# A change to a kernel

A Trainium2 kernel in raw Bass. Each change is traced through the code before it is run; then its result is given, and at the end why.

## The inputs

From the reference program:

~~~python
D_MODEL = 1024
BATCH = 1
SEQ = 512
DEPTH = 1
MIX_WIDTH = D_MODEL
POOL_WIDTH = D_MODEL // 4
POOL_WINDOWS = (2, 4, 8, 16)
POOL_GROUP = POOL_WIDTH // len(POOL_WINDOWS)
HEAD_DIM = 64
ATTN_WIDTH = MIX_WIDTH - POOL_WIDTH
N_HEADS = ATTN_WIDTH // HEAD_DIM
DILATED_CONFIGS = ((128, 1), (512, 4), (2048, 16))
BLOCK = 128
ROPE_THETA = 10000.0
IN_WIDTH = POOL_WIDTH + 3 * ATTN_WIDTH
_FF_RAW = -(-8 * D_MODEL // 3)
D_FF = ((_FF_RAW + 255) // 256) * 256
EPS = 1e-6
CHUNK = 64
Q_BLOCK = 128
H_DIFF = 4
H_FOX = 6
H_CHUNK = 6
N_PREV_CHUNKS = 8
REL_CLIP = 128
D_FF_2 = 2816
CONV_WIDTH = 3
PLE_DIM = 256
NEG_INF = -1e30
W_DIFF = H_DIFF * HEAD_DIM
W_FOX = H_FOX * HEAD_DIM
W_CHUNK = H_CHUNK * HEAD_DIM
MIX_WIDTH_2 = W_DIFF + W_FOX + W_CHUNK
IN_SIZES = (W_DIFF,) * 5 + (W_FOX,) * 3 + (H_FOX,) + (W_CHUNK,) * 3
IN_COLS = sum(IN_SIZES)
IN_SPLITS = tuple(int(c) for c in np.cumsum(IN_SIZES)[:-1])
_drawn_inputs = setup_inputs
def setup_inputs(seed=0):
    out = dict(first_inputs(seed))
    for name, value in second_inputs(seed + 1).items():
        if name != "x":
            out[name + "_2"] = value
    return out
def setup_inputs(seed=0):
    import zlib
    import numpy as np
    out = dict(_drawn_inputs(seed))
    spreads = {}
    factors = {'qk_gain_2': 3.888,
     'lam_params_2': 8.0,
     'subln_gain_2': 5.3,
     'rel_bias_2': 8.0,
     'conv_b_2': 6.306,
     'ln_ple_2': 38.568,
     'ln_ffn_2': 3.699}
    for name, (base, spread) in spreads.items():
        noise = np.random.default_rng([zlib.crc32(name.encode()), seed]).standard_normal(out[name].shape)
        drawn = base * np.exp(spread * noise) if base else spread * noise
        out[name] = __import__('jax').numpy.asarray(drawn.astype(out[name].dtype))
    for name, factor in factors.items():
        out[name] = (out[name] * factor).astype(out[name].dtype)
    return out
~~~

## The kernel

This version passes the check below. Parts that the changes do not touch are left out, as marked.

~~~python
from contextlib import ExitStack
import numpy as np
import concourse.bass as bass
from concourse import mybir
P = 128
S = 512
T = S // P
D = 1024
KB = D // P
FF = 2816
MT = FF // P
HD = 64
EPS = 1e-6
ROOT = 1.0 / 32
CW = 256
# ... lines 16 to 19 left out
HALF = 256
# ... lines 21 to 33 left out
KH = KB // 2
# ... lines 35 to 41 left out
SEVEN = 7
WHOLE = 3
# ... lines 44 to 50 left out
def gate_pieces_done(q, k):
    return SEVEN * q + (k + 4)
# ... lines 53 to 103 left out
    slots, first = Slots({k for k, chunk in enumerate(chunks) if chunk[0] == "d"}), {}
    n = loads = 0
    for k, chunk in enumerate(chunks):
        first[k] = n
# ... lines 108 to 116 left out
        for half in range(1 if chunk[0] == "pool" else 2):
# ... lines 118 to 227 left out
def two_blocks_kernel(nc, A, out):
# ... lines 229 to 233 left out
    N_OUT, N_DOWN, N_UP = D // (RB * P), MT // RB, 2 * (MT // 2)
# ... lines 235 to 239 left out
    C_UP2 = C_OUT2 + N_OUT
# ... lines 241 to 321 left out
        first = (C_UP1, C_UP2)[b]
# ... lines 323 to 343 left out
        first = (9, 7, 4, 0)[t]
        return slice(first, first + t + 1)
    with ExitStack() as ctx:
        def sb(name, shape, dt=F32):
            return ctx.enter_context(nc.sbuf_tensor(name, shape, dt))
        def sem(name):
            return ctx.enter_context(nc.semaphore(name))
# ... lines 351 to 407 left out
        t_lo = [at(f"t_lo{i}", kib, [P, KH, HALF], F32R) for i, kib in enumerate((64, 72, 84))]
        t3_lo = at("t3_lo", 88, [P, KH, HALF], F32R)
        t4_hi = at("t4_hi", 98.5, [P, KH, HALF], F32R)
        t4_lo = [at(f"t4_lo{i}", kib, [P, KH // 2, HALF], F32R) for i, kib in enumerate((96, 106))]
        gate_p1, gate_p35, gate_p5 = (at(f"gate_p{n}", kib, [P, HALF]) for n, kib in ((1, 48), (35, 49), (5, 50)))
        mixT = at("mixT", 0, [P, KB, S])
        work = at("work", 16, [P, T, CW])
        vs = at("vs", 20, [P, 3, T, 2, P], F32R)
        out_hi = [[at(f"out_hi{b}{j}", kib, [P, RB, S], F32R) for j, kib in enumerate(((24, 58), (24, 20))[b])] for b in range(2)]
        out_lo = [[at(f"out_lo{b}{j}", kib, [P, RB, S], F32R) for j, kib in enumerate(((66, 62), (28, 36))[b])] for b in range(2)]
# ... lines 418 to 427 left out
        rope_part = at("rope_part", 44, [P, 2, CW])
        rope_cos = at("rope_cos", 46, [P, T, HD])
        rope_sin = at("rope_sin", 47, [P, T, HD])
        va = at("va", 32, [P, T, CW])
# ... lines 432 to 450 left out
        lo_done = sem("lo_done")
# ... lines 452 to 517 left out
        w_sums = sem("w_sums")
        piece_hi = sem("piece_hi")
        piece_lo = sem("piece_lo")
        part_done = sem("part_done")
# ... lines 522 to 528 stand in the diff
        gate_w_lo = sem("gate_w_lo")
        val_w_hi = sem("val_w_hi")
        val_w_lo = sem("val_w_lo")
        gate_part = sem("gate_part")
# ... lines 533 to 547 left out
        def gate_weights(slot):
            return [w[:, slot, :].rearrange("p (k n) -> p k n", k=KH) for w in (w_raw, w_hi, w_lo)]
        def gate_bank(c, t, at_, wide):
            return ps[:, 0 if c and at_ else 4 * c + t, at_:at_ + wide]
        def gate_pieces(j, t):
            return [(i, at_, wide, G_GATE + T * j + t + (1 if at_ == 0 else 2))
                    for i, (c, t2, at_, wide) in enumerate(GATE_PIECES) if j == 2 * c + 1 and t == t2]
        N_BLOCK = N_UP - 4
        EARLY, LATE = C_UP1 % 2, 1 - C_UP1 % 2
        PLACE = {"S1": (EARLY, 0), "A11": (EARLY, 1), "A12": (EARLY, 2), "S4": (EARLY, 3), "S2": (LATE, 0), "S3": (LATE, 1)}
        TOK1, TOK2 = slice(0, HALF), slice(HALF, S)
        def piece(w, name, e):
            slot, n = PLACE[name] if name != "A22" else (LATE, 2 + e)
            return w[:, slot, QUARTER * n:QUARTER * n + QUARTER].rearrange("p (k n) -> p k n", n=P)
        def block_of(name, e):
            m, half = int(name[1]) - 1, int(name[2]) - 1
            return by_cols((C_UP1 + e) % 2)[0][:, KH * half:KH * half + KH, P * m:P * m + P]
        def piece_source(name, e):
            return w_sum[int(name[1]) - 1][:, :, :] if name[0] == "S" else block_of(name, e)
        def tokens_of(h, half, tok):
            return h[:, KH * half:KH * half + KH, tok]
# ... lines 569 to 572 left out
        GATE_PLACE = {"S1": 0, "S2": 0, "S3": 0, "A11": 1, "A12": 2, "S4": 3, "A22": 3}
        GATE_SLOT, VAL_SLOT = C_UP2 % 2, 1 - C_UP2 % 2
# ... lines 575 to 577 left out
        def gate_block(name):
            m, half = int(name[1]) - 1, int(name[2]) - 1
            return by_cols(GATE_SLOT)[0][:, KH * half:KH * half + KH, P * m:P * m + P]
# ... lines 581 to 584 left out
        def gate_acc(name, e):
            return ps[:, {"A": 4 + e, "B": 6, "C": 7}[name], TOK1]
        def turned_sum2(n):
            return (t_hi[2][:, :, :], t3_lo[:, :, :]) if n == 3 else turned_sum(n)
        def val_quarter(q):
            return slice(QUARTER * q, QUARTER * q + QUARTER)
        def acc(name, e):
            return ps[:, {"A": 4, "B": 5, "C": 6}[name] - 4 * e, 0:HALF]
# ... lines 593 to 596 left out
        early_gate = act_gate[:, 1, TOK1]
# ... lines 598 to 611 left out
        def load_piece(mx, n, piece, pieces):
            k, kb0, kbs = mx.loads[n] if n < len(mx.loads) else (None, 0, 0)
            size = (kbs * width(mx.chunks[k]) if n < len(mx.loads) else CHUNK) // pieces
            return slice(size * piece, size * piece + size)
# ... lines 616 to 618 left out
        def value_columns(t):
            return ps[:, t, CW:CW + P].rearrange("p (h d) -> p h d", d=HD)
# ... lines 621 to 624 left out
        def head_rows(j):
            return slice(HD * j, HD * j + HD), slice(HD * (1 - j), HD * (1 - j) + HD)
# ... lines 627 to 641 left out
        def _(sp):
            def load(c, slot, src, rows=False, first=False):
                if not first:
                    sp.wait_ge(lo_done, 4 * (c - 1))
                dst = (by_rows if rows else by_cols)(slot)[0]
                sp.dma_start(dst, src).then_inc(raw_in[slot], 16)
            def cols(w, col):
                return w.rearrange("(k p) n -> p k n", p=P)[:, :, bass.ds(col, CW)]
            def rows(w):
                return w.rearrange("(j k p) n -> j p k n", p=P, k=RB)
            def row_chunks(w, c0, slots_free=((), ())):
                n = w.shape[0] // (RB * P)
                odd = n % 2
                for sem_, value in slots_free[0]:
                    sp.wait_ge(sem_, value)
                if odd:
                    load(c0, c0 % 2, rows(w)[0], rows=True)
                for sem_, value in slots_free[1]:
                    sp.wait_ge(sem_, value)
                with sp.Fori(0, n // 2) as i:
                    for s in range(2):
                        load(2 * i + (c0 + odd + s), (c0 + odd + s) % 2, rows(w)[2 * i + (odd + s)], rows=True)
            def out_chunks(w, c0, b):
                for j, c in enumerate(OUT_ORDER[b]):
                    load(c0 + j, (c0 + j) % 2, rows(w)[c], rows=True)
            def mixed_pairs(w, c0):
                for i in range(WHOLE):
                    load(c0 + 2 * i, c0 % 2, cols(w, CW * i))
# ... lines 670 to 681 stand in the diff
                for i in range(2):
                    for e, w in enumerate((gate, up)):
                        load(C_UP1 + 2 * i + e, (C_UP1 + e) % 2, cols(w, CW * i))
                for e, w in enumerate((gate, up)):
                    sp.wait_ge(lo_done, 4 * (C_UP1 + e + 3))
                    sp.dma_start(by_cols((C_UP1 + e) % 2)[0], cols(w, 2 * CW)).then_inc(raw_block[e], 16)
                with sp.Fori(1, N_BLOCK // 2) as i:
                    for e, w in enumerate((gate, up)):
                        sp.wait_ge(piece_lo, round_done(2 * i + (e - 2)))
                        sp.wait_ge(w_sums, 8 * i + (4 * e - 4))
                        sp.dma_start(by_cols((C_UP1 + e) % 2)[0], cols(w, CW * i + 2 * CW)).then_inc(raw_block[e], 16)
            def load_projection(mx, n):
# ... lines 694 to 696 left out
                if c >= 2:
                    sp.wait_ge(lo_done, 4 * (c - 1))
                at_ = 0
                for col, wide in columns(mx.chunks[k]):
                    sp.dma_start(dst[:, :, at_:at_ + wide], w[:, :, col:col + wide]).then_inc(raw_in[c % 2], 16)
                    at_ += wide
            def const(dst, src, **kw):
                sp.dma_start(dst, src, **kw).then_inc(const_in, 16)
            def bcast(a, n):
                return bass.AP(a.tensor, a.offset, [[0, P], [1, n]])
            for t in range(T):
                sp.dma_start(x[:, t, :], A["x"][0, P * t:P * t + P, :]).then_inc(x_in[t], 16)
# ... lines 709 to 715 left out
            for half in range(2):
                feat = slice(HD * half, HD * half + HD)
# ... lines 718 to 731 left out
            mixed_pairs(A["w_up_2"][0], C_UP2)
            row_chunks(A["w_down_2"][0], C_DOWN2, [[(gate_w_lo, gate_pieces_done(N_MIXED - 1, 3))], [(val_w_lo, 4 * N_MIXED)]])
            load(C_PP, C_PP % 2, rows(A["w_ple_proj_2"][0])[0], rows=True)
            w = A["w_ple_gate_2"][0].rearrange("(k p) n -> p k n", p=P)
            for j in range(GATE_LOADS):
                (c, half), slot = divmod(j, 2), (C_GATE + j) % 2
                sp.wait_ge(lo_done, 4 * (C_GATE + j - 1))
                sp.dma_start(gate_weights(slot)[0], w[:, KH * half:KH * half + KH, 512 * c:512 * c + 512])\
                    .then_inc(raw_in[slot], 16)
            o = out[0].rearrange("(t p) n -> t p n", p=P)
            for i, (c, t, at_, wide) in enumerate(GATE_PIECES):
                col = slice(512 * c + at_, 512 * c + at_ + wide)
                sp.wait_ge(final_done, i + 1)
                sp.dma_start(o[t, :, col], x[:, t, col]).then_inc(out_in_dram, 16)
            sp.wait_ge(out_in_dram, 16 * len(GATE_PIECES))
        @block.gpsimd
        def _(pool):
# ... lines 749 to 780 left out
            def weights_lo(mx, n, piece):
                c = mx.c0 + n
                lo_split[0] = 4 * c + piece + 1
                if piece == 0:
                    pool.wait_ge(lo_done, 4 * c)
                pool.wait_ge(hi_done, 4 * c + 2 * (piece // 2 + 1))
                q = load_piece(mx, n, piece, 4)
                pool.tensor_tensor(w_lo[:, c % 2, q], w_raw[:, c % 2, q], w_hi[:, c % 2, q].bitcast(F32), ALU.subtract)\
                    .then_inc(lo_done, 1)
            def mixer(mx):
                for s in mx.steps:
# ... lines 792 to 832 left out
                    elif kind in ("widen", "mean", "pool_d"):
# ... lines 834 to 846 left out
                        elif kind == "mean":
# ... lines 848 to 850 left out
                            pool.wait_ge(lo_done, lo_split[0])
# ... lines 852 to 854 left out
                        else:
                            pool.tensor_tensor(d, d, u, ALU.subtract).then_inc(pool_out, 1)
            def first_weights():
# ... lines 858 to 869 stand in the diff
                    ins = pool.tensor_tensor(t, t, more[1], ALU.add)
                    if len(less) > 1:
                        link(ins)
                        ins = pool.tensor_tensor(t, t, less[1], ALU.subtract)
                    ins.then_inc(t_sum2, 1)
# ... lines 875 to 881 stand in the diff
                pool.wait_ge(gate_w_sums, 4 * j + 1)
# ... lines 883 to 889 stand in the diff
                a11, a21, a12, a22 = (block_of(name, e) for name in ("A11", "A21", "A12", "A22"))
                def of_load(ins):
                    return ins.then_inc(w_sums, 1)
# ... lines 893 to 949 left out
            pool.wait_ge(products_done, G_OUT2 + T)
            pool.dma_start(conv_rows[:, 0:3, :], A["conv_w_2"][0].rearrange("j (m q) -> m j q", q=P))\
                .then_inc(conv_in, 16)
# ... lines 953 to 960 stand in the diff
            gain(6, gain_pre[:, :], "ln_ple_2")
            norm(4, False)
        @block.scalar
        def _(act):
            of_block = [0]
            def split_hi(c, slot, quarter, free):
# ... lines 967 to 971 left out
                q = slice(QUARTER * quarter, QUARTER * quarter + QUARTER)
# ... lines 973 to 1016 left out
            def mixer(mx):
                of_block[0] = mx.b
                for s in mx.steps:
# ... lines 1020 to 1022 left out
                    elif kind == "square":
# ... lines 1024 to 1027 left out
                        act.activation(work[:, t, :], ps[:, t, 0:CW], ACT.Square, scale=0.125).then_inc(sq_done, 1)
# ... lines 1029 to 1129 left out
            def block_swiglu():
                def hi(name, e):
                    act.activation(piece(w_hi, name, e), piece_source(name, e), ACT.Copy).then_inc(piece_hi, 1)
# ... lines 1133 to 1136 left out
                def begin():
# ... lines 1138 to 1155 left out
                    hi("S1", 0)
                    act.wait_ge(raw_block[0], 16)
                    hi("A11", 0)
                    hi("A12", 0)
                    act.wait_ge(w_sums, 3)
                    hi("S4", 0)
                    act.wait_ge(products_done, G_UP1 + 8)
                    hi("A22", 0)
# ... lines 1164 to 1167 left out
                    copy(p5, "B", 0)
                    act.wait_ge(w_sums, 5)
                    hi("S1", 1)
# ... lines 1171 to 1173 left out
                    hi("A11", 1)
# ... lines 1175 to 1177 left out
                    hi("A12", 1)
                    act.wait_ge(w_sums, 7)
                    act.wait_ge(part_done, 4)
                    copy(p35, "B", 0)
                    hi("S4", 1)
                    hi("A22", 1)
                def period(p, e, last=False):
# ... lines 1185 to 1188 left out
                    copy(p5, "B", 1 - e)
                    if last:
                        split_hi(C_DOWN1, C_DOWN1 % 2, 0, None)
                    else:
                        act.wait_ge(w_sums, 4 * p + 9)
                        hi("S1", e)
# ... lines 1195 to 1198 left out
                    else:
                        act.wait_ge(raw_block[e], raw_blocks(p + 2, e))
                        hi("A11", e)
# ... lines 1202 to 1210 left out
                    else:
                        hi("A12", e)
# ... lines 1213 to 1216 left out
                    copy(p35, "B", 1 - e)
                    if last:
                        split_hi(C_DOWN1, C_DOWN1 % 2, 3, None)
                    else:
                        act.wait_ge(w_sums, 4 * p + 11)
                        hi("S4", e)
# ... lines 1223 to 1225 left out
                    if not last:
                        hi("A22", e)
# ... lines 1228 to 1234 left out
            def conv_swiglu(c0, g0, hid0):
                def tap(dst, m, src, col, sem_):
                    act.activation(dst[:, m, :], src, ACT.Identity, bias=conv_cols[:, 3, bass.ds(col, 1)],
                                   scale=conv_cols[:, 2, bass.ds(col, 1)]).then_inc(sem_, 1)
                def silu(i, m):
                    act.wait_ge(gate_conv, 2 * i + (m + 1))
                    act.activation(act_gate[:, m, :], act_gate[:, m, :], ACT.Silu).then_inc(gate_silu, 1)
                def hi(name):
                    act.activation(gate_piece(w_hi, name), gate_source(name), ACT.Copy).then_inc(gate_w_hi, 1)
# ... lines 1244 to 1246 left out
                def turned_hi(n):
                    act.wait_ge(t_sum2, n)
                    act.activation(t4_hi[:, :, :] if n == 4 else turned_sum2(n)[0], t_sums[n - 1][:, :, :], ACT.Copy).then_inc(t_hi_done2, 1)
                def copy(dst, name, e):
                    act.activation(dst[:, :], gate_acc(name, e), ACT.Copy).then_inc(gate_copied, 1)
                def whole_pair(i):
# ... lines 1253 to 1261 left out
                            act.wait_ge(hid_done, 2 * i + (hid0 + m - 1))
                        tap(act_gate, m, ps[:, m, :], 2 * i + m, gate_tap)
                    if i < WHOLE - 1:
# ... lines 1265 to 1276 stand in the diff
                        silu(i, m)
                    if i:
                        turned_hi(2 * i - 1)
# ... lines 1280 to 1284 left out
                def mixed_pair(q, e, first=False, last=False):
                    i = q + WHOLE
                    if last:
                        first_rows_hi()
                    if not first:
                        act.wait_ge(gate_part, SEVEN * q)
                        act.activation(ps[:, 1, TOK1], gate_acc("A", 1 - e), ACT.Copy).then_inc(gate_rest, 1)
                        act.wait_ge(gate_w_sums, 4 * q + 3)
                        hi("S4")
                        for quarter in (2, 3):
                            val_hi(quarter)
                        second_tap(q - 1, i - 1)
                    act.wait_ge(gate_part, SEVEN * q + 1)
                    copy(gate_p5, "B", e)
                    act.wait_ge(gate_w_sums, 4 * q + 2)
# ... lines 1300 to 1310 stand in the diff
                    if first:
                        turned_hi(4)
                    act.wait_ge(gate_sum, 3 * q + 2)
                    act.wait_ge(hid_done, 2 * i + (hid0 - 1))
                    tap(act_gate, 0, ps[:, 0, :], 2 * i, gate_tap)
                    silu(i, 0)
                    act.wait_ge(val_part, 2 * q + 1)
                    tap(act_val, 0, ps[:, 2, :], 2 * i + MT, val_tap)
                    if last:
                        for quarter in range(3):
# ... lines 1321 to 1332 stand in the diff
                        act.wait_ge(raw_val, 16 * q + 32)
                        for quarter in (0, 1):
                            val_hi(quarter)
                def split_hi_after(c, quarter, parts):
# ... lines 1337 to 1343 left out
                for i in range(WHOLE):
                    whole_pair(i)
                act.wait_ge(products_done, g0 + 4 * WHOLE)
# ... lines 1347 to 1355 left out
                act.wait_ge(gate_part, SEVEN * q + 7)
                act.activation(ps[:, 1, TOK1], gate_acc("A", 1), ACT.Copy).then_inc(gate_rest, 1)
                second_tap(q, q + WHOLE)
                silu(q + WHOLE, 1)
# ... lines 1360 to 1378 left out
            norm(3, False, G_UP2 - T, [weights_hi(C_UP2, G_UP2 - T + 2), weights_hi(C_UP2 + 1, G_UP2)])
            conv_swiglu(C_UP2, G_UP2, MT)
# ... lines 1381 to 1400 left out
        def _(dve):
# ... lines 1402 to 1406 left out
            def split_lo(c, slot, quarter):
                dve.wait_ge(hi_done, 4 * c + (quarter + 1))
                q = slice(QUARTER * quarter, QUARTER * quarter + QUARTER)
                dve.tensor_tensor(w_lo[:, slot, q], w_raw[:, slot, q], w_hi[:, slot, q].bitcast(F32), ALU.subtract).then_inc(lo_done, 1)
# ... lines 1411 to 1453 left out
            def projection_lo(mx, n):
                def hook():
                    c = mx.c0 + n
                    for piece in range(2):
                        dve.wait_ge(hi_done, 4 * c + 2 * (piece + 1))
                        q = load_piece(mx, n, piece, 2)
                        dve.tensor_tensor(w_lo[:, c % 2, q], w_raw[:, c % 2, q], w_hi[:, c % 2, q].bitcast(F32),
                                          ALU.subtract).then_inc(lo_done, 2)
# ... lines 1462 to 1472 left out
            def rows_of_projection(mx, s):
# ... lines 1474 to 1494 left out
                elif kind == "dv":
                    dve.tensor_copy(va[:, t, :], bank[:, 0:CW]).then_inc(bank_read, 1)
# ... lines 1497 to 1654 left out
            def block_swiglu(st0):
                def lo(name, e, count):
                    dve.wait_ge(piece_hi, count)
                    dve.tensor_tensor(piece(w_lo, name, e), piece_source(name, e), piece(w_hi, name, e).bitcast(F32),
                                      ALU.subtract).then_inc(piece_lo, 1)
# ... lines 1660 to 1682 left out
                def begin():
# ... lines 1684 to 1696 left out
                    for n, name in enumerate(("S1", "A11", "A12", "S4")):
# ... lines 1698 to 1700 left out
                    lo("A22", 0, 5)
                    lo("S2", 0, 6)
                    lo("S1", 1, 7)
                    dve.wait_ge(part_done, 3)
                    dve.wait_ge(part_copied, copies_made(0, 2))
                    dve.tensor_tensor(gate_row[:, TOK1], p1[:, 0, :], acc("C", 0), ALU.add).then_inc(sum_done, 1)
                    lo("A11", 1, 8)
                    lo("S3", 0, 9)
                    lo("A12", 1, 10)
                    lo("S4", 1, 11)
                    lo("A22", 1, 12)
                def sums_to(p, e, m, tok):
                    return (late_gate if m else gate_row[:, tok]) if e == 0 else hid_row(p + (m + 3), tok)
                def period(p, e, last=False, low_turned=None):
                    dve.wait_ge(part_done, parts_done(p, 1))
                    dve.wait_ge(part_copied, copies_made(p, 3))
                    dve.tensor_tensor(sums_to(p, e, 0, TOK2), acc("A", e), p35[:, e, :], ALU.add).then_inc(sum_done, 1)
# ... lines 1718 to 1720 left out
                    else:
                        lo("S1", e, round_done(p + 2, 2))
# ... lines 1723 to 1726 left out
                    else:
                        lo("A11", e, round_done(p + 2, 3))
# ... lines 1729 to 1736 left out
                    dve.tensor_tensor(sums_to(p + 1, 1 - e, 0, TOK1), p1[:, 1 - e, :], acc("C", 1 - e), ALU.add)\
# ... lines 1738 to 1743 left out
                    else:
                        lo("A12", e, round_done(p + 2, 5))
                        lo("S4", e, round_done(p + 2, 6))
                    if e:
                        last_gated(p, e)
                    if not last:
                        lo("A22", e, round_done(p + 2, 7))
# ... lines 1751 to 1753 left out
                    dve.tensor_tensor(sums_to(p, e, 1, TOK2), acc("A", e), p5[:, e, :], ALU.add).then_inc(sum_done, 1)
                def gated(p):
                    row = hid_row(p + 3, slice(0, S))
# ... lines 1757 to 1764 left out
                def last_gated(p, e):
                    dve.wait_ge(part_done, parts_done(p, 7))
                    dve.tensor_tensor(hid_row(p + 4, TOK1), acc("A", e), early_gate, ALU.mult)\
# ... lines 1768 to 1777 left out
                dve.tensor_tensor(hid_row(p + 3, TOK2), acc("A", 1), p35[:, 1, :], ALU.add).then_inc(sum_done, 1)
                gated(p)
                dve.wait_ge(part_done, parts_done(p, 2))
                dve.tensor_tensor(hid_row(p + 4, TOK2), acc("A", 1), p5[:, 1, :], ALU.add).then_inc(sum_done, 1)
                late_gated(p).then_inc(late_gate_read, 1)
                dve.wait_ge(part_done, parts_done(p, 3))
                dve.tensor_tensor(hid_row(p + 4, TOK1), acc("A", 1), early_gate, ALU.mult).then_inc(hid_done, 1)
            def conv_swiglu(c0, g0, st0):
                def taps(dst, m, src, col, ready, count, chain0, done):
# ... lines 1787 to 1789 left out
                                             op0=ALU.mult, op1=ALU.add).then_inc(tap_chain, 1)
                    dve.wait_ge(tap_chain, chain0)
                    return dve.scalar_tensor_tensor(out=dst[:, m, 2:S], in0=src[:, 0:S - 2],
                                                    scalar=conv_cols[:, 0, bass.ds(col, 1)], in1=dst[:, m, 2:S],
# ... lines 1794 to 1801 stand in the diff
                        .then_inc(hid_done, 1)
                def lo(name, count):
                    dve.wait_ge(gate_w_hi, count)
                    dve.tensor_tensor(gate_piece(w_lo, name), gate_source(name), gate_piece(w_hi, name).bitcast(F32),
                                      ALU.subtract).then_inc(gate_w_lo, 1)
# ... lines 1807 to 1811 left out
                def turned_lo(n):
                    dve.wait_ge(t_hi_done2, n)
                    if n == 4:
                        for i, low in enumerate(t4_lo):
                            ks = slice(2 * i, 2 * i + 2)
                            ins = dve.tensor_tensor(low[:, :, :], t_sums[3][:, ks, :], t4_hi[:, ks, :].bitcast(F32), ALU.subtract)
                        ins.then_inc(t_lo_done2, 1)
                        return
                    hi, low = turned_sum2(n)
                    dve.tensor_tensor(low, t_sums[n - 1][:, :, :], hi.bitcast(F32), ALU.subtract).then_inc(t_lo_done2, 1)
                def whole_pair(i):
# ... lines 1823 to 1828 left out
                        dve.wait_ge(conv_cols_done, 1)
                    for m in range(2):
                        gate_taps(i, m, 6 * i + (m + 1))
                    if i < WHOLE - 1:
# ... lines 1833 to 1839 stand in the diff
                    for m in range(2):
                        gated_value(i, m, 6 * i + (2 * m + 3))
                    if i == 1:
                        turned_lo(2)
# ... lines 1844 to 1848 left out
                def mixed_pair(q, e, first=False, last=False):
                    i = q + WHOLE
                    if last:
                        first_rows_lo(st0)
                    if not first:
                        lo("S4", gate_pieces_done(q - 1, 7))
                        for quarter in (2, 3):
                            val_lo(q, quarter)
                    lo("S2", gate_pieces_done(q, 1))
# ... lines 1858 to 1866 stand in the diff
                    if first:
                        turned_lo(4)
                    gated_value(i, 0, 6 * i + 2)
                    add(ps[:, 1, TOK2], "A", e, gate_p5, SEVEN * q + 6, 3 * q + 1, 2 * i)
                    if last:
# ... lines 1872 to 1878 stand in the diff
                for i in range(WHOLE):
                    whole_pair(i)
                for quarter in range(4):
                    val_lo(0, quarter)
# ... lines 1883 to 1887 left out
                i = N_MIXED - 1 + WHOLE
                gate_taps(i, 1, 6 * i + 4)
                gated_value(i, 1, 6 * i + 5)
            def first_weights():
                dve.wait_ge(hi_done, 2)
                q = load_piece(mixers[0], 0, 0, 2)
                dve.tensor_tensor(w_lo[:, 0, q], w_raw[:, 0, q], w_hi[:, 0, q].bitcast(F32), ALU.subtract).then_inc(lo_done, 2)
# ... lines 1895 to 1897 left out
            dve.wait_ge(lo_done, 4 * (C_OUT1 + 2))
# ... lines 1899 to 1906 left out
            dve.wait_ge(lo_done, 4 * (C_OUT2 + 2))
            row_products((mixT, 1), N_OUT, C_OUT2, G_OUT2, N_OUT + N_DOWN, start=2)
            norm(3, False, G_UP2 - T, [weights_lo(C_UP2), weights_lo(C_UP2 + 1)])
            conv_swiglu(C_UP2, G_UP2, 2 * N_OUT + N_DOWN)
# ... lines 1911 to 1918 left out
            for j in range(GATE_LOADS):
                for t in range(T):
                    if j + 1 < GATE_LOADS:
                        split_lo(C_GATE + j + 1, (C_GATE + j + 1) % 2, t)
                    for i, at_, wide, _ in gate_pieces(j, t):
                        gate, col = sig[:, i % 2, 0:wide], slice(512 * (j // 2) + at_, 512 * (j // 2) + at_ + wide)
                        dve.wait_ge(pp_done, t + 1)
                        dve.wait_ge(sig_done, i + 1)
                        link(dve.tensor_tensor(gate, gate, pp[:, t, col], ALU.mult))
                        dve.tensor_tensor(x[:, t, col], x[:, t, col], gate, ALU.add).then_inc(final_done, 1)
        @block.tensor
        def _(pe):
            def products(out_, pairs, first=True, last=True):
                for n, (s_hi, s_lo, m_hi, m_lo) in enumerate(pairs):
# ... lines 1933 to 1953 left out
            def turned_projection(bank, m, slot):
                _, hi, lo = by_cols(slot)
                col = slice(P * m, P * m + P)
# ... lines 1957 to 1960 left out
            def own_bank(mx, s):
                if mx.returned[s]:
                    sem_, value = mx.returned[s]
                    pe.wait_ge(by_semaphore(sem_), value)
                return mx.bank[s]
            def first_product(mx, t, bank, hi, lo):
                tok = slice(P * t, P * t + P)
                pe.wait_ge(h_hi_done, t + 1)
                for w in (hi, lo):
                    for i in range(KH):
                        if t == 0 and w is lo:
                            pe.wait_ge(lo_done, i + 1)
# ... lines 1973 to 1976 left out
                for i in range(KH):
                    mm = pe.matmul(bank, h_lo[:, i, tok], hi[:, i, :], start=False, stop=False, skip_group_check=True)
                mm.then_inc(products_done, 1)
            def mixer(mx):
                for s in mx.steps:
                    kind, of = s[0], mx.cnt.of[s]
                    if kind == "proj":
# ... lines 1984 to 2006 left out
                        for i in range(KH):
                            if t == 0:
                                pe.wait_ge(lo_done, 4 * (mx.c0 + n) + i + 1)
# ... lines 2010 to 2012 left out
                    elif kind == "poolproj":
                        k, m, part = s[1:]
                        n = mx.load_at[k, 0]
                        if m == 0:
                            pe.wait_ge(lo_done, 4 * (mx.c0 + n) + part + 1)
# ... lines 2018 to 2026 left out
                    elif kind == "out":
# ... lines 2028 to 2034 left out
                        if t == 0:
                            pe.wait_ge(hi_done, 4 * (mx.c_out + j + 1))
                            pe.wait_ge(st_lo_done, mx.st0 + j + 1)
                            pe.wait_ge(lo_done, 4 * (mx.c_out + j + 1))
# ... lines 2039 to 2134 left out
            def row_products(n, c0, st0, b, start=0, order=range(T), bank_waits={}, between={}):
                def chunk(j, jslot, first=False):
                    pe.wait_ge(lo_done, 4 * j + 4 * (c0 + 1))
                    pe.wait_ge(st_lo_done, j + (st0 + 1))
                    js = jslot % 2
                    for t in (order if first else range(T)):
                        if first:
                            if t in between:
                                between[t]()
# ... lines 2144 to 2150 left out
                for late, t in LAST_TILES:
                    j = n - 2 + late
                    if t == 0:
                        pe.wait_ge(lo_done, 4 * (c0 + j + 1))
# ... lines 2155 to 2158 left out
            def up_products(c0, b, gate_read, gate0, hid0, small_turns=None):
                def of_half(which, m, half):
                    _, hi, lo = by_cols((c0 + which) % 2)
                    tok, col = slice(256 * half, 256 * half + 256), slice(P * m, P * m + P)
                    for q in range(4):
                        if m == 0 and half == 0:
                            pe.wait_ge(lo_done, 4 * (c0 + which) + q + 1)
# ... lines 2166 to 2169 left out
                def pair(i):
                    for which in range(2):
                        pe.wait_ge(lo_done, 8 * i + 4 * (c0 + which + 1))
# ... lines 2173 to 2191 left out
                for i in range(1, 2 if b == 1 else WHOLE):
                    pair(i)
            def part(bank, name, e, rows_hi, rows_lo, first, count):
                pe.wait_ge(piece_lo, count)
                hi, lo = piece(w_hi, name, e), piece(w_lo, name, e)
                products(bank, [(hi[:, k, :], lo[:, k, :], rows_hi[:, k, :], rows_lo[:, k, :]) for k in range(KH)],
                         first=first, last=True).then_inc(part_done, 1)
            def of_tokens(half, tok):
                return tokens_of(h_hi, half, tok), tokens_of(h_lo, half, tok)
            def block_period(p, e, first=False):
# ... lines 2202 to 2207 left out
                part(acc("B", 1 - e), "S1", 1 - e, *turned_sum(1), True, round_done(p + 1, 2))
# ... lines 2209 to 2212 left out
                part(acc("A", 1 - e), "A11", 1 - e, *of_tokens(0, TOK1), True, round_done(p + 1, 3))
# ... lines 2214 to 2217 left out
                part(acc("C", 1 - e), "A12", 1 - e, *of_tokens(1, TOK1), True, round_done(p + 1, 5))
                pe.wait_ge(part_copied, copies_made(p + 1, 1))
                part(acc("B", 1 - e), "S4", 1 - e, *of_tokens(1, TOK2), False, round_done(p + 1, 6))
# ... lines 2221 to 2223 left out
                part(acc("A", e), "A22", e, *turned_sum(4), False, round_done(p, 7))
            def block_products():
                pe.wait_ge(t_lo_done, 1)
                part(acc("B", 0), "S1", 0, *turned_sum(1), True, 1)
                part(acc("A", 0), "A11", 0, *of_tokens(0, TOK1), True, 2)
                part(acc("C", 0), "A12", 0, *of_tokens(1, TOK1), True, 3)
                pe.wait_ge(part_copied, copies_made(0, 1))
                part(acc("B", 0), "S4", 0, *of_tokens(1, TOK2), False, 4)
# ... lines 2232 to 2237 left out
            def gate_part_of(name, e, bank, rows_hi, rows_lo, first, count):
                pe.wait_ge(gate_w_lo, count)
                hi, lo = gate_piece(w_hi, name), gate_piece(w_lo, name)
                low = [t4_lo[k // 2][:, k % 2, :] if rows_lo is None else rows_lo[:, k, :] for k in range(KH)]
                products(gate_acc(bank, e), [(hi[:, k, :], lo[:, k, :], rows_hi[:, k, :], low[k]) for k in range(KH)],
                         first=first, last=True).then_inc(gate_part, 1)
            def mixed_pair(q, e, first=False, last=False):
                i = q + WHOLE
                if first:
# ... lines 2247 to 2256 stand in the diff
                if first:
                    pe.wait_ge(t_lo_done2, 2)
                pe.wait_ge(gate_copied, 3 * q + 2)
                gate_part_of("S2", e, "A", *turned_sum2(2), False, gate_pieces_done(q, 1))
# ... lines 2261 to 2266 left out
                gate_part_of("S3", e, "A", *turned_sum2(3), False, gate_pieces_done(q, 3))
                pe.wait_ge(hid_done, 2 * i + MT)
                _, hi, lo = by_cols(VAL_SLOT)
                for half in range(2):
                    mm = products(ps[:, 3, :], [(hi[:, k, P:CW], lo[:, k, P:CW], h_hi[:, k, :], h_lo[:, k, :])
                                                for k in range(KH * half, KH * half + KH)], first=half == 0, last=half == 1)
                    if half:
                        mm.then_inc(val_part, 1)
                    if half == (0 if last else 1):
# ... lines 2276 to 2278 left out
                        gate_part_of("A22", e, "A", t4_hi, None, False, gate_pieces_done(q, 2))
# ... lines 2280 to 2288 left out
            def last_p4():
                pe.wait_ge(sum_done, sums_read(N_BLOCK - 1, 2))
                part(acc("A", 1), "A22", 1, *turned_sum(4), False, round_done(N_BLOCK - 1, 7))
# ... lines 2292 to 2307 left out
            row_products(N_DOWN, C_DOWN1, N_OUT, 2, order=(2, 3, 1, 0),
                         bank_waits={2: [(gate_silu, MT)], 3: [(hid_done, MT - 1)], 1: [(late_gate_read, 1)],
                                     0: [(hid_done, MT)]}, between={3: last_p7, 1: last_p4})
            mixer(mixers[1])
            row_products(N_OUT, C_OUT2, N_OUT + N_DOWN, 3, start=2)
            up_products(C_UP2, 3, gate_conv, 0, MT, turn_small)
# ... lines 2314 to 2316 left out
            pe.wait_ge(lo_done, 4 * (C_PP + 1))
# ... lines 2318 to 2322 left out
            for j in range(GATE_LOADS):
                c, half = divmod(j, 2)
                _, hi, lo = gate_weights((C_GATE + j) % 2)
                for t in range(T):
                    if t == 0:
                        pe.wait_ge(lo_done, 4 * (C_GATE + j + 1))
                    if half == 0:
                        pe.wait_ge(pp_done, 2 * c + t // 2 + 1)
                    tok, pieces = slice(P * t, P * t + P), gate_pieces(2 * c + 1, t)
                    for i, at_, wide, _ in pieces:
                        col = slice(at_, at_ + wide)
                        if half == 0 and c and at_:
                            pe.wait_ge(sig_done, 1)
                        mm = products(gate_bank(c, t, at_, wide),
                                      [(h_hi[:, KH * half + k, tok], h_lo[:, KH * half + k, tok], hi[:, k, col], lo[:, k, col])
                                       for k in range(KH)], first=half == 0, last=half == 1)
# ... lines 2339 to 2375 left out
    arrays, A = {}, {}
    for name, a in given.items():
        arrays[f"in_{name}_dram"] = a
        A[name] = nc.dram_tensor(f"in_{name}_dram", a.shape, mybir.dt.from_np(a.dtype), kind="ExternalInput").ap()
# ... lines 2380 to 2383 left out
~~~

## The check

Each version is built for the chip and then run in the instruction-level simulator with its race detector on. The run must end, and the outputs must be finite and agree with the reference within bounds. A version can fail by a data race, a semaphore race, a deadlock, NaN or inf, wrong values, a read of memory that it has not written, or a refusal by the build. The simulator fills memory that was never written with NaN and refuses most reads of bytes that still belong to an earlier tile.

## Change 1, to the kernel above

~~~diff
--- before.py
+++ after.py
@@ -522,7 +522,7 @@
         sum_done = sem("sum_done")
         part_copied = sem("part_copied")
         late_gate_read = sem("late_gate_read")
-        raw_gate = sem("raw_gate")
+        raw_gate = [sem("raw_gate0"), sem("raw_gate1")]
         raw_val = sem("raw_val")
         gate_w_sums = sem("gate_w_sums")
         gate_w_hi = sem("gate_w_hi")
@@ -670,12 +670,16 @@
                     load(c0 + 2 * i + 1, (c0 + 1) % 2, cols(w, CW * i + FF))
                 gate, val = by_cols(GATE_SLOT)[0], by_cols(VAL_SLOT)[0]
                 sp.wait_ge(lo_done, 4 * (c0 + 2 * WHOLE - 1))
-                sp.dma_start(gate, cols(w, CW * WHOLE)).then_inc(raw_gate, 16)
+                for half in range(2):
+                    ks = slice(KH * half, KH * half + KH)
+                    sp.dma_start(gate[:, ks, :], cols(w, CW * WHOLE)[:, ks, :]).then_inc(raw_gate[half], 16)
                 sp.wait_ge(lo_done, 4 * (c0 + 2 * WHOLE))
                 sp.dma_start(val, cols(w, CW * WHOLE + FF)).then_inc(raw_val, 16)
                 with sp.Fori(1, N_MIXED) as q:
-                    sp.wait_ge(gate_w_lo, gate_pieces_done(q - 1, 3))
-                    sp.dma_start(gate, cols(w, CW * q + CW * WHOLE)).then_inc(raw_gate, 16)
+                    for half, (sem_, value) in enumerate(((gate_w_sums, 4 * q), (gate_w_lo, gate_pieces_done(q - 1, 2)))):
+                        ks = slice(KH * half, KH * half + KH)
+                        sp.wait_ge(sem_, value)
+                        sp.dma_start(gate[:, ks, :], cols(w, CW * q + CW * WHOLE)[:, ks, :]).then_inc(raw_gate[half], 16)
                     sp.wait_ge(val_w_lo, 4 * q)
                     sp.dma_start(val, cols(w, CW * q + (CW * WHOLE + FF))).then_inc(raw_val, 16)
             def blocks(gate, up):
@@ -858,12 +862,14 @@
                 pool.wait_ge(lo_done, 2)
                 for piece in (2, 3):
                     weights_lo(mixers[0], 0, piece)
-            def token_sums():
+            def token_sums(numbers):
                 pool.wait_ge(h_lo_done, 4 * T)
                 t1, t2, t3, t4 = (t[:, :, :] for t in t_sums)
                 b11, b12, b21, b22 = ([tokens_of(h, half, tok).bitcast(F32) for h in (h_hi, h_lo)]
                                       for half, tok in ((0, TOK1), (0, TOK2), (1, TOK1), (1, TOK2)))
                 for n, (t, more, less) in enumerate(((t1, b12, b11), (t2, b22, [t1]), (t3, b22, b12), (t4, b21, [t2]))):
+                    if n + 1 not in numbers:
+                        continue
                     if n in (1, 3):
                         pool.wait_ge(t_sum2, n)
                     link(pool.tensor_tensor(t, more[0], less[0], ALU.subtract))
@@ -875,7 +881,8 @@
             def gate_sums(j, first=False):
                 s1, s2, s3, s4 = (gate_w_sum(n) for n in (1, 2, 3, 4))
                 a11, a21, a12, a22 = (gate_block(name) for name in ("A11", "A21", "A12", "A22"))
-                pool.wait_ge(raw_gate, 16 * j + 16)
+                for half in range(2):
+                    pool.wait_ge(raw_gate[half], 16 * j + 16)
                 if not first:
                     pool.wait_ge(gate_w_lo, SEVEN * j)
                 pool.tensor_tensor(s1, a21, a22, ALU.add).then_inc(gate_w_sums, 1)
@@ -883,7 +890,7 @@
                 pool.tensor_tensor(s2, s1, a11, ALU.subtract).then_inc(gate_w_sums, 1)
                 pool.wait_ge(gate_w_sums, 4 * j + 2)
                 pool.tensor_tensor(s4, a12, s2, ALU.subtract).then_inc(gate_w_sums, 1)
-                pool.wait_ge(gate_w_lo, SEVEN * j + 3)
+                pool.wait_ge(gate_w_lo, SEVEN * j + 2)
                 pool.tensor_tensor(s3, a11, a21, ALU.subtract).then_inc(gate_w_sums, 1)
             def block_sums(j, e, first=False):
                 s1, s2, s3, s4 = (s[:, :, :] for s in w_sum)
@@ -953,8 +960,10 @@
             pool.dma_start(conv_rows[:, 3, :], A["conv_b_2"][0].rearrange("(m q) -> m q", q=P)).then_inc(conv_in, 16)
             pool.dma_start(p_tok[:, :, :], A["p_2"][0, 0].rearrange("(t p) n -> p t n", p=P)).then_inc(p_in, 16)
             norm(3, False)
-            token_sums()
+            pool.wait_ge(lo_done, 4 * (C_UP2 + 4))
+            token_sums((1, 2, 3))
             gate_sums(0, first=True)
+            token_sums((4,))
             with pool.Fori(1, N_MIXED) as q:
                 gate_sums(q)
             pool.wait_ge(gate_part, SEVEN * N_MIXED)
@@ -1265,12 +1274,13 @@
                         for q in range(4):
                             split_hi(2 * i + (c0 + 2), c0 % 2, q, 4 * i + (g0 + 2))
                     else:
-                        act.wait_ge(raw_gate, 16)
+                        for half in range(2):
+                            act.wait_ge(raw_gate[half], 16)
                         act.wait_ge(products_done, 4 * i + (g0 + 2))
                         hi("A11")
-                        hi("A12")
                         act.wait_ge(gate_w_sums, 1)
                         hi("S1")
+                        hi("A12")
                         act.wait_ge(gate_w_sums, 3)
                         hi("S4")
                     for m in range(2):
@@ -1300,11 +1310,11 @@
                     hi("S2")
                     act.wait_ge(gate_part, SEVEN * q + 2)
                     copy(gate_p1, "A", e)
-                    if not first:
-                        silu(i - 1, 1)
                     act.wait_ge(gate_part, SEVEN * q + 4)
                     copy(gate_p35, "B", e)
                     hi("A22")
+                    if not first:
+                        silu(i - 1, 1)
                     act.wait_ge(gate_part, SEVEN * q + 5)
                     act.wait_ge(gate_w_sums, 4 * q + 4)
                     hi("S3")
@@ -1321,12 +1331,12 @@
                             split_hi_after(C_DOWN2, quarter, SEVEN * q + 6)
                         split_hi_after(C_DOWN2, 3, SEVEN * q + 7)
                     else:
-                        act.wait_ge(raw_gate, 16 * q + 32)
+                        act.wait_ge(raw_gate[0], 16 * q + 32)
                         hi("A11")
-                        hi("A12")
                         act.wait_ge(gate_part, SEVEN * q + 6)
                         act.wait_ge(gate_w_sums, 4 * q + 5)
                         hi("S1")
+                        hi("A12")
                     act.wait_ge(val_part, 2 * q + 2)
                     tap(act_val, 1, ps[:, 3, :], 2 * i + (MT + 1), val_tap)
                     if not last:
@@ -1794,8 +1804,10 @@
                                                     op0=ALU.mult, op1=ALU.add).then_inc(done, 1)
                 def gate_taps(i, m, chain0):
                     taps(act_gate, m, ps[:, m, :], 2 * i + m, gate_tap, 2 * i + (m + 1), chain0, gate_conv)
-                def gated_value(i, m, chain0):
+                def gated_value(i, m, chain0, between=None):
                     taps(act_val, m, ps[:, 2 + m, :], 2 * i + (MT + m), val_tap, 2 * i + (m + 1), chain0, tap_chain)
+                    if between:
+                        lo(*between)
                     dve.wait_ge(tap_chain, chain0 + 1)
                     dve.wait_ge(gate_silu, 2 * i + (MT + m + 1))
                     dve.tensor_tensor(hid_row(2 * i + m, slice(0, S)), act_gate[:, m, :], act_val[:, m, :], ALU.mult)\
@@ -1833,7 +1845,7 @@
                         for q in range(4):
                             split_lo(2 * i + (c0 + 2), c0 % 2, q)
                     else:
-                        for n, name in enumerate(("A11", "A12", "S1", "S4")):
+                        for n, name in enumerate(("A11", "S1", "A12", "S4")):
                             lo(name, n + 1)
                     if i:
                         turned_lo(2 * i - 1)
@@ -1858,9 +1870,10 @@
                     if not first:
                         gate_taps(i - 1, 1, 6 * i - 2)
                     add(ps[:, 0, TOK1], "C", e, gate_p1, SEVEN * q + 3, 3 * q + 2, 2 * i - 1)
-                    if not first:
-                        gated_value(i - 1, 1, 6 * i - 1)
-                    lo("A22", gate_pieces_done(q, 2))
+                    if first:
+                        lo("A22", gate_pieces_done(q, 2))
+                    else:
+                        gated_value(i - 1, 1, 6 * i - 1, between=("A22", gate_pieces_done(q, 2)))
                     add(ps[:, 0, TOK2], "A", e, gate_p35, SEVEN * q + 5, 3 * q + 3, 2 * i - 1)
                     lo("S3", gate_pieces_done(q, 3))
                     gate_taps(i, 0, 6 * i + 1)
@@ -1872,7 +1885,7 @@
                         for quarter in range(4):
                             split_lo(C_DOWN2, C_DOWN2 % 2, quarter)
                     else:
-                        for n, name in enumerate(("A11", "A12", "S1")):
+                        for n, name in enumerate(("A11", "S1", "A12")):
                             lo(name, gate_pieces_done(q, 4 + n))
                         for quarter in (0, 1):
                             val_lo(q + 1, quarter)
@@ -2247,10 +2260,10 @@
                     pe.wait_ge(t_lo_done2, 1)
                 else:
                     pe.wait_ge(gate_copied, 3 * q)
-                gate_part_of("S1", e, "B", *turned_sum2(1), True, SEVEN * q + 3)
+                gate_part_of("S1", e, "B", *turned_sum2(1), True, SEVEN * q + 2)
                 if not first:
                     pe.wait_ge(gate_rest, q)
-                gate_part_of("A11", e, "A", *of_tokens(0, TOK1), True, SEVEN * q + 3)
+                gate_part_of("A11", e, "A", *of_tokens(0, TOK1), True, SEVEN * q + 2)
                 gate_part_of("A12", e, "C", *of_tokens(1, TOK1), True, SEVEN * q + 3)
                 pe.wait_ge(gate_copied, 3 * q + 1)
                 gate_part_of("S4", e, "B", *of_tokens(1, TOK2), False, SEVEN * q + 4)
~~~

### Trace

1. The diff, in order.
   - `raw_gate` becomes two semaphores, one per half of the k blocks.
   - SP loads the first mixed gate block as two DMAs. In the loop, half 0 waits `gate_w_sums >= 4q` and half 1 waits `gate_w_lo >= gate_pieces_done(q-1, 2)`.
   - `token_sums(numbers)` is split around `gate_sums(0)`, behind a new `lo_done` wait.
   - `gate_sums` waits for both halves, and S3 waits `SEVEN*j + 2` instead of `+3`.
   - Act and DVE make A11, S1, A12 instead of A11, A12, S1.
   - `silu(i-1, 1)` moves behind `hi("A22")`, and `lo("A22")` moves inside `gated_value`.
   - PE lowers its S1 and A11 waits to `7q+2`.

2. Piece numbering. `gate_pieces_done(q,k) = 7q+k+4`. DVE now makes A11, S1, A12, S4 as 1 to 4 in the last whole pair, then in pair 0 S2=5, A22=6, S3=7, then A11=8, S1=9, A12=10, and in pair 1 S4=11, S2=12. Act's order is A11, S1, A12, S4; S2, A22, S3; A11, S1, A12; S4. The orders agree, so each `lo(name, count)` waits for its own high piece. For q=1, `gate_pieces_done(0, 4+n)` gives 8, 9, 10 for A11, S1, A12, and S4 waits `gate_pieces_done(0,7)=11`.

3. PE waits. S1 waits `7q+2` (S1 is exactly that), A11 `7q+2` (it is 7q+1), A12 `7q+3`, S4 `7q+4`, S2 `7q+5`, S3 `7q+7`, A22 `7q+6`. Every product sees its own low piece.

4. Can a high piece overwrite one PE still reads? `GATE_PLACE` puts S1, S2, S3 at place 0, A11 at 1, A12 at 2, and S4, A22 at 3. PE's parts count S1=1, A11=2, A12=3, S4=4, S2=5, S3=6, A22=7.
   - `hi("S2")` follows `gate_part >= 7q+1`; `hi("A22")` follows `7q+4`; `hi("S3")` follows `7q+5`.
   - The next `hi("A11")` follows the earlier `7q+4` and `7q+5` waits; the next S1 follows `7q+6`; A12, now after it, follows too.
   - The next S4 follows `7(q+1)`, which is A22.

   The low pieces inherit this through `gate_w_hi`.

5. Which bytes does each half hold? `gate_block` takes half `int(name[2]) - 1`, so half 0 is A11 and A21, and half 1 is A12 and A22. Is half 0 reloaded too early?
   - For q=1 SP waits `gate_w_sums >= 4`. The fourth increment is S3, `a11 - a21`, the last sum on Pool; S1, S2 and S4 increment before it.
   - S3 itself waits `gate_w_lo >= 7j+2`, so A11's low piece, and the Act read before it, are done.

   All readers of half 0 are covered, and the middle trip q=4 (16 sums, S3 behind `gate_w_lo >= 23`) has the same relation.

6. Half 1 for q=1 waits `gate_w_lo >= 6`, the A22 low piece. A12's is 3. The S1 sum reads a22 and the S4 sum reads a12; their low pieces, 2 and 4, follow those sums. No reader of half 1 remains after 6.

7. Do the readers of the new data wait for both DMAs? Pool waits each half at `16j+16` before S1. Act waits `raw_gate[0] >= 16q+32` and reads only A11; `hi("A12")` now comes after `gate_w_sums >= 4q+5`, which Pool raises only after seeing half 1. That explains the reordering, and it closes the read of unfinished bytes. In the last whole pair Act waits both halves at 16.
   The Trainium skill's DMA page warns that two DMAs in flight on one semaphore can meet a wait together. Here each half's next DMA is issued only behind work that saw the former one complete, so each semaphore has one in flight.

8. S3's earlier wait. Formerly piece 3 was S1; now piece 2 is. If the S3 sum shares S1's buffer, which the wait suggests, S1's Act and DVE reads are finished at `7j+2`, and Pool's own s1 read is covered because S4 waited `4j+2`. The body of `gate_w_sum` is left out; nothing printed makes A12 a needed condition.

9. Split token sums. Does the new wait `lo_done >= 4*(C_UP2+4)` close a cycle? It needs chunks C_UP2+2 and +3. `whole_pair(0)` splits C_UP2+2 with `split_hi`/`split_lo` and no turned sum, since `turned_hi(2*i-1)` stands under `if i`. The lines for C_UP2+3 are left out. Pool's conv DMAs and `norm(3, False)` stand before the wait, so pair 0 does not need later Pool work. Sums 1, 2 and 3 follow, in time for pairs 1 and 2.

10. Sum 4 now follows `gate_sums(0)`. That needs `gate_w_lo >= 2` for its S3, and DVE makes those pieces before `turned_lo(3)`, with sum 3 already issued. The t4 branch still waits `t_sum2 >= 3`, reads t2 and h, and increments to 4. Act reaches `turned_hi(4)` after `hi("S3")`, and nothing in `gate_sums(0)` waits for t4. The increments keep the order 1, 2, 3, 4. No cycle.

11. The silu move. In pair q DVE runs `gate_taps(i-1,1)`, the C add, the value taps, `lo("A22")`, then the `gate_silu` wait. Act runs the p1 copy, waits `7q+4`, copies p35, does `hi("A22")`, then silu.
    - `hi("A22")` needs PE's S4, which needs the p5 copy and piece `7q+4`, both earlier; silu needs `gate_conv`, raised by `gate_taps` earlier on DVE.
    - The inserted `lo` raises `gate_w_lo`, not `tap_chain`, so the `chain0+1` wait keeps its count.
    - `silu(i-1,1)` still precedes `silu(i,0)`. The later overwrite of `act_val[:,1]` waits `val_part >= 2q+2`, behind PE's `hid_done >= 2i+MT`.

    That order holds for q=1 as for the last pair, whose down loads still wait `gate_pieces_done(N_MIXED-1, 3)` for all seven pieces.

12. The last pair makes no next A11, S1 or A12, and the gate loop ends at q = N_MIXED-1, so no load is left unread. The half DMAs are `[P, 4, 256]` slices on both sides, fp32 raw to raw, legal from SP; one more semaphore is small against the 256 on the core, of which some are reserved.

13. Forecast: the riskiest new access is half 0's reload beneath Pool's S3 sum, closed by `gate_w_sums >= 4q` together with S3's wait at `7j+2`. The next, A12's read of half 1, closes through `gate_w_sums >= 4q+5`. No fault is met in the printed lines; the remaining risk lies in the unseen layout of `gate_w_sum`.

Verdict before the run: it passes the check (chance of passing: 86 in 100).

### Result

The version passed the check. It also gave the right result on a Trainium2 chip.

## Why change 1 passed

A near version failed with a semaphore race:

~~~text
SemaphoreRace: Activation (I-3461) waits for semaphore $198 raw_gate >= 48, which can be met by SP (I-419) (incremented it to 48) and also by SP (I-431) (incremented it to 64): on hardware the wait may pass after either.
~~~

From that version to this one:

~~~diff
--- before.py
+++ after.py
@@ -523,5 +523,5 @@
         part_copied = sem("part_copied")
         late_gate_read = sem("late_gate_read")
-        raw_gate = sem("raw_gate")
+        raw_gate = [sem("raw_gate0"), sem("raw_gate1")]
         raw_val = sem("raw_val")
         gate_w_sums = sem("gate_w_sums")
@@ -673,5 +673,5 @@
                 for half in range(2):
                     ks = slice(KH * half, KH * half + KH)
-                    sp.dma_start(gate[:, ks, :], cols(w, CW * WHOLE)[:, ks, :]).then_inc(raw_gate, 16)
+                    sp.dma_start(gate[:, ks, :], cols(w, CW * WHOLE)[:, ks, :]).then_inc(raw_gate[half], 16)
                 sp.wait_ge(lo_done, 4 * (c0 + 2 * WHOLE))
                 sp.dma_start(val, cols(w, CW * WHOLE + FF)).then_inc(raw_val, 16)
@@ -680,5 +680,5 @@
                         ks = slice(KH * half, KH * half + KH)
                         sp.wait_ge(sem_, value)
-                        sp.dma_start(gate[:, ks, :], cols(w, CW * q + CW * WHOLE)[:, ks, :]).then_inc(raw_gate, 16)
+                        sp.dma_start(gate[:, ks, :], cols(w, CW * q + CW * WHOLE)[:, ks, :]).then_inc(raw_gate[half], 16)
                     sp.wait_ge(val_w_lo, 4 * q)
                     sp.dma_start(val, cols(w, CW * q + (CW * WHOLE + FF))).then_inc(raw_val, 16)
@@ -882,5 +882,6 @@
                 s1, s2, s3, s4 = (gate_w_sum(n) for n in (1, 2, 3, 4))
                 a11, a21, a12, a22 = (gate_block(name) for name in ("A11", "A21", "A12", "A22"))
-                pool.wait_ge(raw_gate, 32 * j + 32)
+                for half in range(2):
+                    pool.wait_ge(raw_gate[half], 16 * j + 16)
                 if not first:
                     pool.wait_ge(gate_w_lo, SEVEN * j)
@@ -1274,5 +1275,6 @@
                             split_hi(2 * i + (c0 + 2), c0 % 2, q, 4 * i + (g0 + 2))
                     else:
-                        act.wait_ge(raw_gate, 32)
+                        for half in range(2):
+                            act.wait_ge(raw_gate[half], 16)
                         act.wait_ge(products_done, 4 * i + (g0 + 2))
                         hi("A11")
@@ -1330,5 +1332,5 @@
                         split_hi_after(C_DOWN2, 3, SEVEN * q + 7)
                     else:
-                        act.wait_ge(raw_gate, 32 * q + 48)
+                        act.wait_ge(raw_gate[0], 16 * q + 32)
                         hi("A11")
                         act.wait_ge(gate_part, SEVEN * q + 6)
~~~

The easiest place to break is the pair of half loads. SP sends half 0 behind `gate_w_sums >= 4q` and half 1 behind `gate_w_lo >= gate_pieces_done(q - 1, 2)`, and nothing makes half 1 wait for half 0 to land. Act needs only half 0 for its next `hi("A11")`, so `act.wait_ge(raw_gate[0], 16 * q + 32)` must count that half alone, and the two-semaphore declaration makes it so. A12 lies in half 1. Its `hi("A12")` now follows `gate_w_sums >= 4q+5`, which Pool raises after waiting for both halves.

The near version put both halves on one `raw_gate`. The first two loads reach 32, and the next trip's halves add to 48 and 64. Act waited for `32 * q + 48`, which is 48 at q = 0, and the message says that I-419 (to 48) and I-431 (to 64) can both meet it. They are likely the two half loads of that trip.

The rule that decides comes from the message: a wait must not be one that an increment it does not count can help to meet, when that increment is ordered neither after the wait nor after the increments that the wait counts. The Trainium skill's DMA page gives the chip's side: each engine adds its own +1, so two DMAs in flight on one semaphore can fill the count early. A11 read from stale bytes could follow; that was not run on a chip.

The trace in hindsight. The forecast was right. Step 7 decided it: it counted each half on its own semaphore, found one DMA in flight on each, and tied A12's read to `gate_w_sums >= 4q+5`. Recounted: pieces 5, 6, 7 then 8 to 11; 16 sums and 23 at q = 4; 56 low pieces for the down loads, as `7*7 + 3 + 4`.

Step 8 rests on the unprinted body of `gate_w_sum`, and step 9 on the unprinted split of chunk C_UP2+3. The pass settles both for the simulator, and the right result on the chip agrees there. No second fault was named.

To carry over. When one load is split into DMAs that can be in flight together, and a reader waits for only one part, check that each part has its own semaphore and that a reader of the other part waits on something raised after that part landed.
